# A change to a kernel

A Trainium2 kernel in raw Bass. Each change is traced through the code before it is run; then its result is given, and at the end why.

## The inputs

From the reference program:

~~~python
D_MODEL = 1024
BATCH = 1
SEQ = 1024
DEPTH = 2
DEC_BATCH = 8
DEC_SEQ = 16
PAST_LEN = 256
CHUNK = 64
HGRN_BLOCK = 16
N_AB = (DEPTH + 1) // 2
N_C = DEPTH // 2
H_A = 8
HD_A = 64
W_A = H_A * HD_A
LORA_W = 64
LORA_A = 64
LORA_G = 128
A_COLS = 3 * W_A + LORA_W + LORA_A + LORA_G
A_SPLITS = (W_A, 2 * W_A, 3 * W_A, 3 * W_A + LORA_W, 3 * W_A + LORA_W + LORA_A)
LNX_EPS = 64e-5
H_B = 16
HD_B = 64
W_B = H_B * HD_B
G_B = 2
N_B = 128
CONV_W = 4
XBC = W_B + 2 * G_B * N_B
B_COLS = W_B + XBC + H_B
IN_AB = A_COLS + B_COLS
MIX_AB = W_A + W_B
H_C = 8
DK_C = 128
DV_C = 128
W_C = H_C * DK_C
IN_C = 4 * W_C
D_FF = -(-8 * D_MODEL // (3 * 256)) * 256
kernel_name = 'rwkv7_mamba2_hgrn2_streaming_encoder_step'
~~~

The reference program's inputs, by name, type and shape:

~~~text
x_prompt: float32 [1, 1024, 1024]
x_sample: float32 [8, 16, 1024]
state_rwkv: float32 [8, 1, 8, 64, 64]
state_rwkv_shift: float32 [8, 1, 1792]
state_ssm: float32 [8, 1, 16, 64, 128]
state_conv: float32 [8, 1, 3, 1536]
state_hgrn: float32 [8, 1, 8, 128, 128]
c_prompt: float32 [1, 1024]
c_sample: float32 [8, 1024]
norm_mix_w: float32 [2, 1024]
norm_ffn_w: float32 [2, 1024]
norm_out_w: float32 [1024]
ada_w: float32 [2, 1024, 6144]
ada_b: float32 [2, 6144]
w_in_ab: float32 [1, 1024, 4368]
w_out_ab: float32 [1, 1536, 1024]
mu_a: float32 [1, 1792]
w0: float32 [1, 512]
w2: float32 [1, 64, 512]
a0: float32 [1, 512]
a2: float32 [1, 64, 512]
g2: float32 [1, 128, 512]
k_k: float32 [1, 512]
k_a: float32 [1, 512]
r_k: float32 [1, 8, 64]
lnx_w: float32 [1, 512]
lnx_b: float32 [1, 512]
conv_w: float32 [1, 4, 1536]
conv_b: float32 [1, 1536]
dt_bias: float32 [1, 16]
a_log: float32 [1, 16]
d_skip: float32 [1, 16]
norm_b_w: float32 [1, 1024]
w_in_c: float32 [1, 1024, 4096]
w_out_c: float32 [1, 1024, 1024]
lb_param: float32 [1, 1024]
norm_c_w: float32 [1, 1024]
w_gate: float32 [2, 1024, 2816]
w_up: float32 [2, 1024, 2816]
w_down: float32 [2, 2816, 1024]
~~~

## The kernel

This version passes the check below. Parts that the changes do not touch are left out, as marked.

~~~python
import math
from contextlib import ExitStack, contextmanager
import concourse.bass as bass
from concourse import mybir
F32 = mybir.dt.float32
F32R = mybir.dt.float32r
ACT = mybir.ActivationFunctionType
ALU = mybir.AluOpType
ds = bass.ds
P = 128
D = 1024
KD = D // P
TP = 1024
NS, LS = 8, 16
T = TP + NS * LS
SHIFTS = 10
NT = T // P
NTP = TP // P
CH = 384
# ... lines 20 to 31 left out
A_COLS = 1792
NA = A_COLS // P
JR, JK, JV, JWA, JG = 0, 4, 8, 12, 13
JZ, JX, JB, JC = 14, 22, 30, 32
XBC = 1536
NXBC = XBC // P
HB = 16
IN_AB = 4368
NAB = IN_AB // P
IN_C = 4096
NC_ = IN_C // P
HALO = 3
# ... lines 44 to 52 left out
def bc(ap, axis, n):
    ap = ap.unsqueeze(axis)
    shape = list(ap.shape)
# ... lines 56 to 66 left out
    def sb(self, name, shape, dt=F32):
        return self.ctx.enter_context(self.nc.sbuf_tensor(f"{self.name}_{name}", shape, dt))
# ... lines 69 to 76 left out
def prologue(nc, g, A):
    KS = 2
    PER = KD // KS
    with Phase(nc, "pro") as ph:
# ... lines 81 to 94 left out
        (step, params_in, cond_in, states_in, silu_done, cond_T, params_T, conv_T, first_out, x_T, x_out,
         pm_zero, k_done, rows_out, turned, mod_done, summed, squared) = ph.sems(
            "step params_in cond_in states_in silu_done cond_T params_T conv_T first_out x_T x_out "
# ... lines 98 to 115 left out
        def _(act):
# ... lines 117 to 123 left out
            nc.scalar.activation(sc_rows[:, :], c_rows[:, :], ACT.Silu).then_inc(silu_done, 1)
# ... lines 125 to 170 left out
        def _(dve):
# ... lines 172 to 186 left out
            nc.vector.tensor_copy(g.shiftT[:, :, :], pq[:, 0, 256:256 + NA * NS].rearrange("p (k s) -> p k s", s=NS)
                                  ).then_inc(first_out, 1)
            dve.wait_ge(conv_T, 1)
            nc.vector.tensor_copy(g.convT[:, :, :], pq[:, 1, 0:NXBC * NS * 3].rearrange("p (k s) -> p k s", s=NS * 3))
# ... lines 191 to 203 left out
        def _(pe):
# ... lines 205 to 219 left out
            pe.wait_ge(silu_done, 1)
# ... lines 221 to 233 left out
            for j in range(NA):
                ins = turn(pq[:, 0, 256 + j * NS:256 + (j + 1) * NS], shift_rows[:, j * P:(j + 1) * P], g.ident[0:NS, 0:NS])
            ins.then_inc(params_T, 1)
            for j in range(NXBC):
# ... lines 238 to 274 left out
class Later:
# ... lines 276 to 319 left out
    def take_rows(self, act, slot):
        if slot not in self.ended:
            return
        quad = self.ended[slot]
        act.wait_ge(self.step_done, (quad + 1) * KD)
        if quad:
            act.wait_ge(self.turned, quad)
        self.nc.scalar.copy(self.rows, self.acc).then_inc(self.rows_out, 1)
# ... lines 328 to 337 left out
class Ring:
# ... lines 339 to 347 left out
    def load(self, sp, s, u, kt, src, at, cols=P):
# ... lines 349 to 353 left out
        sp.dma_start(self.raw[:, u, 0:kt, 0:cols], src[:, :, ds(at, cols)]).then_inc(self.raw_in[u], 16)
# ... lines 355 to 365 left out
    def split_step(self, pool, s, u, kt, cols=P, by_half=False, others=False):
        nc = self.nc
        raw, wH, wL = (t[:, u, 0:kt, 0:cols] for t in (self.raw, self.wH, self.wL))
# ... lines 369 to 391 left out
    def multiply(self, pe, s, u, kt, xH, xL, before=None, rows=P, wide=False, by_half=False, ks=None, passed=None):
# ... lines 393 to 399 left out
        def parts(k, low):
            if before:
                before(k, low)
            if by_half and k == kt // 2 and not low:
# ... lines 404 to 407 left out
    def products(self, u, kt, ks, chunks, xH, xL, before=None, rows=P, wide=False, passed=None):
        def product(w, x, k, c):
            n = CH + (SHIFTS if wide and c == NCH - 1 else 0)
# ... lines 411 to 449 left out
def project_gates(nc, g, weights):
    n_pairs = NC_ // 2
    QUERY, FORGET, VALUE, GATE = range(4)
# ... lines 453 to 459 left out
    def kind(j, u):
        return ((FORGET, VALUE) if half <= j < half + HC else (QUERY, GATE))[u]
    with Phase(nc, "in_c") as ph:
# ... lines 463 to 467 left out
        free = g.xT[:, :, :].rearrange("p k c -> p (k c)")
# ... lines 469 to 483 left out
        def _(sp):
# ... lines 485 to 489 left out
            def to_pT(row, ap, signal):
                sp.dma_start(g.pT[row * P:(row + 1) * P, HALO:HALO + T], ap).then_inc(signal, 16)
# ... lines 492 to 508 left out
            for j in range(n_pairs):
# ... lines 510 to 515 left out
                if j == half + HC + 1:
# ... lines 517 to 519 left out
                    sp.dma_start(g.late_first[:, :, :],
                                 g.pT[3 * HC * P:5 * HC * P, HALO:HALO + P].rearrange("(j p) c -> p j c", p=P)
# ... lines 522 to 580 left out
        def _(act):
# ... lines 582 to 606 left out
            for j in range(1, n_pairs):
# ... lines 608 to 631 left out
                m.act_group(act, j, lambda act, j: room_free(act, 0, j), meanwhile)
# ... lines 633 to 636 left out
        def _(dve):
# ... lines 638 to 661 left out
            for j in range(1, n_pairs):
                if kind(j - 1, 1) == GATE:
# ... lines 664 to 676 left out
class GatedAdd:
# ... lines 678 to 681 left out
    def vector(self, dve, s, u, first, before, last):
# ... lines 683 to 685 left out
        two = 2 * CH
        for lo, hi, part, m in ((0, two, acc[:, u, 0:2, 0:CH], CH),
                                (two, TP, acc[:, u, 2:3, 0:TP - two], TP - two)):
# ... lines 689 to 695 left out
        nc.vector.tensor_tensor(self.tmp[:, u, :].rearrange("p (s t) -> p s t", t=LS),
                                acc[:, u, 2, TP - two:CH].rearrange("p (s t) -> p s t", t=LS),
# ... lines 698 to 709 left out
def mixer_out(nc, g, weights, parts, gate, name, following, states_out, x_in, room=None):
    parked = g.hidden
    kt = max(parts)
    with Phase(nc, name) as ph:
# ... lines 714 to 721 left out
        for i, n in enumerate(parts):
            table.append((sum(parts[:i]), n, i * half))
# ... lines 724 to 748 left out
        def _(pe):
            for k0, n, first in table:
                def before(k, low):
                    pe.wait_ge(lo_done if low else hi_done, k0 + k + 1)
# ... lines 753 to 799 left out
SLOTS = 4
B11, B21, T1, T2, B22, T3, T4 = range(7)
BX, BY, BZ, BV, BFAR1, BFAR2, BSUM = range(7)
class Mixed:
    def __init__(self, nc, g, ph, layer, which, groups, out1, out2, room, room2, tail=True, rstd=None, ms=None):
# ... lines 805 to 811 stand in the diff
        self.rstd = ph.sb("rstd", [P, T]) if rstd is None else rstd
        by_k = lambda ap: ap[:, 0:KD * NS * LS].rearrange("p (k c) -> p k c", c=NS * LS)
        self.ms = by_k(self.rstd if ms is None else ms)
        self.bias = ph.sb("bias", [P, 2, SHIFTS])
        self.acc = ph.ps("acc", [P, 8, BANK])
# ... lines 817 to 844 left out
    def low(self, pool, slot, src, hi, n, lo):
# ... lines 846 to 863 left out
    def samples_high(self, act):
        copy, at = self.nc.scalar.copy, CH - NS * LS
        act.wait_ge(self.ms_step, 1)
        copy(self.hH[:, :, at:CH], self.ms).then_inc(self.ms_step, 1)
        for a, n in ((CH, SEQS), (CH + SEQS, SHIFTS - SEQS)):
            copy(self.hH[:, :, a:a + n], self.sh[:, :, 0:n]).then_inc(self.ms_step, 1)
    def pool_first(self, pool):
        low, S = self.low, self.S
        pool.wait_ge(self.first_in, self.first)
        low(pool, 2, self.A11, self.a11_hi, 1, self.a11_lo)
        low(pool, 3, self.A12, self.a12_hi, 1, self.a12_lo)
        self.sums(pool, 0)
        low(pool, 0, self.A22, self.a22_hi, 1, self.a22_lo)
        low(pool, 1, self.A21, self.a21_hi, 1, self.a21_lo)
        low(pool, 2, S[:, 0], self.s1_hi, 1, self.s1_lo)
        low(pool, 3, S[:, 1], self.s2_hi, 1, self.s2_lo)
        self.differences(pool, 0)
        low(pool, 2, S[:, 1], self.s4_hi, 1, self.s4_lo)
        low(pool, 1, S[:, 0], self.s3_hi, 1, self.s3_lo)
    def pool_group(self, pool, j, meanwhile=None):
        low, S = self.low, self.S
        pool.wait_ge(self.raw1_in, 16 * j)
        low(pool, 2, self.A11, self.a11_hi, j + 1, self.a11_lo)
        if meanwhile:
            meanwhile()
        low(pool, 3, self.A12, self.a12_hi, j + 1, self.a12_lo)
        self.sums(pool, j)
        low(pool, 0, S[:, 0], self.s1_hi, j + 1, self.s1_lo)
        low(pool, 1, S[:, 1], self.s2_hi, j + 1, self.s2_lo)
        self.differences(pool, j)
        low(pool, 2, S[:, 1], self.s4_hi, j + 1, self.s4_lo)
        low(pool, 3, self.A22, self.a22_hi, j + 1, self.a22_lo)
        low(pool, 0, S[:, 0], self.s3_hi, j + 1, self.s3_lo)
        low(pool, 1, self.A21, self.a21_hi, j + 1, self.a21_lo)
    def product(self, slot, bank, x, start=True, stop=True, n=CH, before=None):
        for k in range(HALF):
            if before:
                before(k)
            for w, lows in ((self.WH, (0, 1)), (self.WL, (0,))):
                for low in lows:
                    ins = self.nc.tensor.matmul(self.acc[:, bank, 0:n], w[:, slot, k, :], x(low, k),
                                                start=start and k == 0 and w is self.WH and low == 0,
                                                stop=stop and k == HALF - 1 and w is self.WL, skip_group_check=True)
        return ins
    def mixed(self, slot, bank, which, **more):
        return self.product(slot, bank, lambda low, k: (self.BH, self.BL)[low][:, which, k, :], **more)
    def far(self, slot, bank, half, first, before=None):
        return self.product(slot, bank, lambda low, k: (self.hH, self.hL)[low][:, half * HALF + k, 0:CH + SHIFTS],
                            start=first, stop=not first, n=CH + SHIFTS, before=before)
# ... lines 913 to 922 left out
    def pe_first(self, pe):
        mixed, far = self.mixed, self.far
# ... lines 925 to 927 left out
        mixed(3, BY, B21, before=lambda k: pe.wait_ge(self.b_lo, HALF + k + 1)).then_inc(self.p2_mm, 1)
        pe.wait_ge(self.samples_ready, 1)
        far(2, BFAR1, 0, True, before=lambda k: pe.wait_ge(self.h_lo, k + 1)).then_inc(self.far1a_mm, 1)
        far(3, BFAR1, 1, False, before=lambda k: pe.wait_ge(self.h_lo, HALF + k + 1)).then_inc(self.far1_mm, 1)
        pe.wait_ge(self.a22_lo, 1)
        far(0, BFAR2, 1, True).then_inc(self.far2b_mm, 1)
        pe.wait_ge(self.a21_lo, 1)
        far(1, BFAR2, 0, False).then_inc(self.far2_mm, 1)
        self.token_sums(pe, 0)
        pe.wait_ge(self.s1_lo, 1)
        mixed(2, BZ, T1, before=lambda k: pe.wait_ge(self.t_lo, k // 2 + 1)).then_inc(self.p5_mm, 1)
# ... lines 939 to 944 left out
        mixed(2, BV, B22, before=lambda k: pe.wait_ge(self.b_lo, 2 * HALF + k + 1)).then_inc(self.p3_mm, 1)
        pe.wait_ge(self.c11_done, 1)
        mixed(0, BY, T4, before=lambda k: pe.wait_ge(self.t_lo, 5 + k // 2)).then_inc(self.p4_mm, 1)
# ... lines 948 to 950 left out
    def pe_group(self, pe, j, between=lambda n: None):
        mixed, far = self.mixed, self.far
        pe.wait_ge(self.a11_lo, j + 1)
        pe.wait_ge(self.far1_out, j)
        far(2, BFAR1, 0, True).then_inc(self.far1a_mm, 1)
# ... lines 956 to 958 left out
        far(3, BFAR1, 1, False).then_inc(self.far1_mm, 1)
# ... lines 960 to 974 left out
        far(3, BFAR2, 1, True).then_inc(self.far2b_mm, 1)
# ... lines 976 to 981 left out
        far(1, BFAR2, 0, False).then_inc(self.far2_mm, 1)
# ... lines 983 to 1004 left out
    def act_first(self, act):
        nc, g, high, S = self.nc, self.g, self.high, self.S
        def far_high(first):
            for k in range(first, first + HALF):
                self.scaled(self.hH[:, k, 0:TP - 2 * CH], g.xT[:, k, 2 * CH:TP], k, self.h_hi)
# ... lines 1010 to 1068 left out
    def act_group(self, act, j, free1, after_s2=None, after_s4=None, at_end=None):
        high, S = self.high, self.S
        act.wait_ge(self.p7_mm, j)
        act.wait_ge(self.s1_set, j + 1)
        high(0, S[:, 0], self.s1_hi)
        act.wait_ge(self.far2_mm, j)
        act.wait_ge(self.s2_set, j + 1)
        high(1, S[:, 1], self.s2_hi)
        if after_s2:
            after_s2()
        free1(act, j)
        self.take_p1(act, j)
        act.wait_ge(self.s4_set, j + 1)
        high(2, S[:, 1], self.s4_hi)
        if after_s4:
            after_s4()
        act.wait_ge(self.far1_mm, j + 1)
        act.wait_ge(self.p2_mm, j + 1)
        high(3, self.A22, self.a22_hi)
        act.wait_ge(self.p5_mm, j + 1)
        act.wait_ge(self.s3_set, j + 1)
        high(0, S[:, 0], self.s3_hi)
        self.take_u2(act, j)
        high(1, self.A21, self.a21_hi)
        if at_end:
            at_end()
# ... lines 1095 to 1112 left out
    def dve_first(self, dve):
# ... lines 1114 to 1120 left out
        tt(self.hL[:, :, at:CH], ms, self.hH[:, :, at:CH].bitcast(F32), ALU.subtract)
        for a, n in ((CH, SEQS), (CH + SEQS, SHIFTS - SEQS)):
            ins = tt(self.hL[:, :, a:a + n], self.sh[:, :, 0:n], self.hH[:, :, a:a + n].bitcast(F32), ALU.subtract)
        ins.then_inc(self.samples_ready, 1)
        for k in range(KD):
            dve.wait_ge(self.h_hi, k + 1)
            self.nc.vector.scalar_tensor_tensor(
                self.hL[:, k, 0:TP - 2 * CH], self.g.xT[:, k, 2 * CH:TP], self.sc[:, k, 0:1],
                self.hH[:, k, 0:TP - 2 * CH].bitcast(F32), ALU.mult, ALU.subtract).then_inc(self.h_lo, 1)
# ... lines 1130 to 1170 left out
    def take_far(self, dve, j, n):
# ... lines 1172 to 1175 left out
        self.nc.vector.tensor_copy(bias, self.acc[:, bank, CH:CH + SHIFTS]).then_inc(out_done, 1)
# ... lines 1177 to 1179 left out
class FirstMixed(Mixed):
# ... lines 1181 to 1190 left out
    def shift_part(self, slot, half, first):
        for k in range(HALF):
            for w, xs in ((self.WH, (self.hH, self.hL)), (self.WL, (self.hH,))):
                for x in xs:
                    ins = self.nc.tensor.matmul(self.acc[:, BFAR1, CH:CH + SHIFTS], w[:, slot, k, :],
                                                x[:, half * HALF + k, CH:CH + SHIFTS],
                                                start=first and k == 0 and w is self.WH and x is self.hH,
                                                stop=not first and k == HALF - 1 and w is self.WL, skip_group_check=True)
        return ins
    def far_tokens(self, pe, slot, half, first):
        return self.product(slot, BFAR1, lambda low, k: (self.hH, self.hL)[low][:, half * HALF + k, 0:CH], start=first,
                            stop=not first, before=lambda k: pe.wait_ge(self.h_lo, half * HALF + k + 1))
    def pe_first(self, pe):
        mixed, far, nc, g = self.mixed, self.far, self.nc, self.g
# ... lines 1205 to 1207 left out
        mixed(3, BY, B21, before=lambda k: pe.wait_ge(self.b_lo, HALF + k + 1)).then_inc(self.p2_mm, 1)
# ... lines 1209 to 1223 left out
        far(0, BFAR2, 1, True).then_inc(self.far2b_mm, 1)
        pe.wait_ge(self.a21_lo, 1)
        far(1, BFAR2, 0, False).then_inc(self.far2_mm, 1)
        self.token_sums(pe, 0)
        pe.wait_ge(self.s1_lo, 1)
        mixed(2, BZ, T1, before=lambda k: pe.wait_ge(self.t_lo, k // 2 + 1)).then_inc(self.p5_mm, 1)
# ... lines 1230 to 1235 left out
        mixed(2, BV, B22, before=lambda k: pe.wait_ge(self.b_lo, 2 * HALF + k + 1)).then_inc(self.p3_mm, 1)
        pe.wait_ge(self.c11_done, 1)
        mixed(0, BY, T4, before=lambda k: pe.wait_ge(self.t_lo, 5 + k // 2)).then_inc(self.p4_mm, 1)
# ... lines 1239 to 1241 left out
    def act_first(self, act):
        nc, g, high, S, at = self.nc, self.g, self.high, self.S, CH - NS * LS
        def far_high(first):
            for k in range(first, first + HALF):
                self.scaled(self.hH[:, k, 0:TP - 2 * CH], g.xT[:, k, 2 * CH:TP], k, self.h_hi)
# ... lines 1247 to 1261 left out
        nc.scalar.copy(self.hH[:, :, at:CH], self.ms).then_inc(self.ms_step, 1)
# ... lines 1263 to 1272 left out
        for a, n in ((CH, SEQS), (CH + SEQS, SHIFTS - SEQS)):
            ins = nc.scalar.copy(self.hH[:, :, a:a + n], self.sh[:, :, 0:n])
# ... lines 1275 to 1303 left out
    def dve_first(self, dve):
# ... lines 1305 to 1313 left out
        tt(self.hL[:, :, at:CH], ms, self.hH[:, :, at:CH].bitcast(F32), ALU.subtract).then_inc(self.ms_lo, 1)
        for k in range(KD):
            dve.wait_ge(self.h_hi, k + 1)
            nc.vector.scalar_tensor_tensor(
                self.hL[:, k, 0:TP - 2 * CH], g.xT[:, k, 2 * CH:TP], self.sc[:, k, 0:1],
                self.hH[:, k, 0:TP - 2 * CH].bitcast(F32), ALU.mult, ALU.subtract).then_inc(self.h_lo, 1)
# ... lines 1320 to 1325 left out
        for a, n in ((CH, SEQS), (CH + SEQS, SHIFTS - SEQS)):
            ins = tt(self.hL[:, :, a:a + n], self.sh[:, :, 0:n], self.hH[:, :, a:a + n].bitcast(F32), ALU.subtract)
# ... lines 1328 to 1341 left out
        self.low_of_difference(dve, T3, 3)
        dve.wait_ge(self.rstd_done, 1)
def project_mixers(nc, g, A):
    N, rest = NAB // 2, IN_AB % P
# ... lines 1346 to 1353 stand in the diff
        later = Later(nc, g, ph, acc[:, BSUM, :], acc[:, BSUM + 1, :], g.ada_rows, 3 * N, 6, g.spare[:, :])
        (parked, stored0, stored1, cleared, spare_free, small_in, masks, copied, biased, mixed_, taken, shifted, tap, conv_done,
         silu_done, rest_in, rest_hi, rest_lo, rest_mm, rest_out, rest_step, rest_taken) = ph.sems(
            "parked stored0 stored1 cleared spare_free small_in masks copied biased mixed tails_taken shifted tap conv_done "
            "silu_done rest_in rest_hi rest_lo rest_mm rest_out rest_step rest_taken")
        stored = (stored0, stored1)
        block = ph.block()
        ada = A["ada_w"].rearrange("l (k p) n -> p l k n", p=P)
# ... lines 1362 to 1373 stand in the diff
            else:
                m.out = m.middle[:, 0:two], g.spare[:, 0:two]
        @block.sync
        def _(sp):
            src = A["w_in_ab"][0].rearrange("(k p) n -> p k n", p=P)
            columns = lambda j, u: src[:, :, tile_at(j, u) * P:(tile_at(j, u) + 1) * P]
# ... lines 1380 to 1388 stand in the diff
            m.load2(sp, 0, columns(0, 1))
            for i, k in enumerate(range(KD // 2, KD, 2)):
                sp.dma_start(m.rooms[i], ada[:, 0, k:k + 2, 0:D]).then_inc(g.shift_in, 16)
            for k in range(KD):
# ... lines 1393 to 1395 left out
            for j in range(1, N):
                if j == 1:
                    sp.wait_ge(spare_free, 1)
                later.load(sp, ada, 3 * j - 1)
                store(2 * j - 2)
                later.load(sp, ada, 3 * j)
# ... lines 1402 to 1404 left out
                else:
                    sp.wait_ge(m.s3_set, N)
                    sp.dma_start(g.raw[:, 0, :, 0:rest], src[:, :, NAB * P:IN_AB]).then_inc(rest_in, 16)
                later.load(sp, ada, 3 * j + 1)
                if j + 1 < N:
                    m.load2(sp, j + 1, columns(j + 1, 1))
            sp.wait_ge(later.step_done, later.n)
            for sem in stored:
                sp.wait_ge(sem, 16 * NA // 2)
            columns_, w2, g2 = first_of_rwkv(g)
            sp.dma_start(columns_, columns_of(g, 0, NA, 0)).then_inc(g.columns_in, 16)
# ... lines 1416 to 1421 left out
            sp.dma_start(g.pT[NAB * P:IN_AB, HALO:HALO + T], rest_cols).then_inc(rest_out, 16)
# ... lines 1423 to 1426 left out
        def _(pool):
# ... lines 1428 to 1473 left out
            for h in range(2):
                pool.wait_ge(rest_hi, h + 1)
                nc.gpsimd.tensor_tensor(m.WL[:, 2 + h, :, 0:rest], g.raw[:, 0, h * HALF:(h + 1) * HALF, 0:rest],
                                        m.WH[:, 2 + h, :, 0:rest].bitcast(F32), ALU.subtract).then_inc(rest_lo, 1)
            pool.wait_ge(small_in, 64)
        @block.tensor
        def _(pe):
            m.pe_first(pe)
            for j in range(1, N):
                m.pe_group(pe, j, lambda n: later.multiply(pe, 3 * j + n))
            pe.wait_ge(rest_lo, 2)
            far = lambda low, k: (m.hH, m.hL)[low][:, k, :]
            block_of = lambda which: lambda low, k: (m.BH, m.BL)[low][:, which, k % HALF, :]
            of_chunk = (((block_of(B11),), (block_of(B21),)), ((block_of(B11), block_of(T1)), (block_of(B22),)), ((far,), (far,)))
            for c, halves in enumerate(of_chunk):
                bank, n = REST_BANKS[c], CH + (SHIFTS if c == NCH - 1 else 0)
                pe.wait_ge((m.c12_done, m.far1_out, m.u3_copied)[c], N)
                for h, xs in enumerate(halves):
                    for x in xs:
                        for w, low in ((m.WH, 0), (m.WH, 1), (m.WL, 0)):
                            for k in range(HALF):
                                ins = nc.tensor.matmul(acc[0:rest, bank, 0:n], w[:, 2 + h, k, 0:rest], x(low, h * HALF + k),
                                                       start=h == 0 and k == 0 and x is xs[0] and w is m.WH and low == 0,
                                                       stop=h == 1 and k == HALF - 1 and w is m.WL, skip_group_check=True)
                ins.then_inc(rest_mm, 1)
        @block.scalar
# ... lines 1500 to 1509 stand in the diff
                act.wait_ge((m.far1_added, m.far2_added)[u], j + 1)
                if n in GATE:
                    nc.scalar.activation(out[:, u, 0:TP], out[:, u, 0:TP], ACT.Silu, bias=bias[:, u, 0:1])
                    nc.scalar.activation(out[:, u, TP:T], out[:, u, TP:T], ACT.Silu).then_inc(biased, 1)
                    return
                before = seq(cols[:, u], HALO + TP)[:, :, 0:HALO]
                if n in RWKV:
                    copy(before[:, :, HALO - 1], g.shiftT[:, n, :]).then_inc(copied, 1)
                else:
                    copy(before, g.convT[:, n - JX, :].rearrange("p (s c) -> p s c", c=TAIL)).then_inc(copied, 1)
# ... lines 1520 to 1530 stand in the diff
                nc.scalar.activation(samples(out[:, u]), seq(work[:, u], HALO + TP)[:, :, 0:LS], ACT.Silu,
                                     bias=g.colB[:, at:at + 1]).then_inc(silu_done, 1)
            def take_u3(j):
                sums_at(j)
                place_free(j, 1)
                m.take_u3(act, j)
# ... lines 1537 to 1547 stand in the diff
                    later.take_rows(act, 3 * j + 1)
                if j > 1:
                    m.act_ahead(act, j)
                    add_bias_of(j - 1, 0)
                    take_u3(j - 1)
                    m.act_second(act, j)
                else:
                    take_u3(0)
                    m.act_second(act, 1)
                    add_bias_of(0, 0)
# ... lines 1558 to 1564 stand in the diff
                copy(m.WH[:, 2 + h, :, 0:rest], g.raw[:, 0, h * HALF:(h + 1) * HALF, 0:rest]).then_inc(rest_hi, 1)
            act.wait_ge(m.p3_mm, N)
            rest_high(0)
            take_u3(N - 1)
            act.wait_ge(m.p4_mm, N)
            rest_high(1)
            add_bias_of(N - 1, 1)
        @block.vector
        def _(dve):
            tt, stt = nc.vector.tensor_tensor, nc.vector.scalar_tensor_tensor
            rstd = m.rstd
            def far_of(j, u):
                bank, out_done, added = ((BFAR1, m.far1_out, m.far1_added), (BFAR2, m.far2_out, m.far2_added))[u]
# ... lines 1578 to 1590 stand in the diff
                       rstd[:, TP:T].rearrange("p (s t) -> p s t", t=LS), ALU.mult)
                nc.vector.tensor_copy(bias[:, u, :], acc[:, bank, CH:CH + SHIFTS]).then_inc(out_done, 1)
                dve.wait_ge(out_done, j + 1)
                tt(v, v, bc(bias[:, u, 1:SEQS], 2, LS), ALU.add).then_inc(added, 1)
            def first_far(u):
                bank, out_done = ((BFAR1, m.far1_out), (BFAR2, m.far2_out))[u]
                dve.wait_ge((m.far1_mm, m.far2_mm)[u], 1)
                tt(first_far_room(u), acc[:, bank, 0:CH], rstd[:, two:T], ALU.mult)
                nc.vector.tensor_copy(bias[:, u, :], acc[:, bank, CH:CH + SHIFTS]).then_inc(out_done, 1)
            def first_far_room(u):
                return g.spare[:, two + u * CH:two + (u + 1) * CH]
            def place_first(u):
                room, far = m.out[u], first_far_room(u)
                dve.wait_ge((m.far1_out, m.far2_out)[u], 1)
                dve.wait_ge((m.c12_done, m.c21_done)[u], 1)
                nc.vector.tensor_copy(cols[:, u, HALO + two:HALO + TP], far[:, 0:TP - two])
                tt(seq(cols[:, u], HALO + TP)[:, :, HALO:], far[:, TP - two:CH].rearrange("p (s t) -> p s t", t=LS),
                   bc(bias[:, u, 1:SEQS], 2, LS), ALU.add).then_inc((m.far1_added, m.far2_added)[u], 1)
                tt(cols[:, u, HALO:HALO + two], room, rstd[:, 0:two], ALU.mult).then_inc((m.near1, m.near2)[u], 1)
            def sums2(j):
                v = m.out[1]
                dve.wait_ge(m.u3_copied, j + 1)
                tt(v[:, CH:two], v[:, 0:CH], acc[:, BZ, 0:CH], ALU.add).then_inc(m.c22_done, 1)
                dve.wait_ge(m.p4_mm, j + 1)
                tt(v[:, 0:CH], v[:, 0:CH], acc[:, BY, 0:CH], ALU.add).then_inc(m.c21_done, 1)
            def weigh2(j):
                dve.wait_ge(m.c21_done, j + 1)
                tt(m.out[1], m.out[1], rstd[:, 0:two], ALU.mult).then_inc(m.near2, 1)
            def tails(p):
                u = p % 2
                v = cols[:, u, TP:TP + SEQS * (HALO + LS)].rearrange("p (s c) -> p s c", c=HALO + LS)[:, :, 0:TAIL]
                nc.vector.tensor_copy(g.tails[:, sequence[p], :].rearrange("p (s c) -> p s c", c=TAIL), v).then_inc(taken, 1)
            def mix(p):
# ... lines 1624 to 1658 stand in the diff
            later.zero()
            dve.wait_ge(m.t_lo, 6)
            first_far(0)
            m.add_c12(dve, 0)
            first_far(1)
            sums2(0)
            dve.wait_ge(parked, 16 * KD)
            nc.vector.memset(cols, 0.0).then_inc(cleared, 1)
# ... lines 1667 to 1674 left out
            for j in range(1, N):
                finish(2 * j - 1)
                sums_at(j)
                later.take_mod(dve, 3 * j - 1)
                far_of(j, 0)
                m.add_c11(dve, j)
                later.take_mod(dve, 3 * j)
                m.add_c12(dve, j)
                m.weigh1(dve, j)
                finish(2 * j)
                later.take_mod(dve, 3 * j + 1)
                sums2(j)
# ... lines 1687 to 1693 stand in the diff
                         ALU.mult)
            nc.vector.tensor_copy(rest_bias, acc[0:rest, REST_BANKS[2], CH:CH + SHIFTS]).then_inc(rest_step, 1)
            dve.wait_ge(rest_step, 1)
            nc.vector.tensor_scalar(rest_cols[:, 0:TP], rest_cols[:, 0:TP], rest_bias[:, 0:1], None, ALU.add)
            v = samples(rest_cols)
            tt(v, v, bc(rest_bias[:, 1:SEQS], 2, LS), ALU.add).then_inc(rest_taken, 1)
def ffn(nc, g, A, layer, following=None):
    parts = (2, 4, 4, 4, 4, 4)
    N = KF
    first_k = [sum(parts[:p]) for p in range(len(parts))]
    part_with = [p for p, n in enumerate(parts) for _ in range(n)]
    n_down = KD * len(parts)
    with Phase(nc, f"ffn{layer}") as ph:
# ... lines 1707 to 1713 left out
        silu_done, multiplied, hidden_done, stored = ph.sems("silu_done multiplied hidden_done stored")
# ... lines 1715 to 1720 left out
        two = 2 * CH
# ... lines 1722 to 1789 left out
        def _(pe):
# ... lines 1791 to 1793 left out
            for i in range(n_down):
                p, n = part_of(i)
                slot, u, kt = down_slot(i), i % 2, parts[p]
                pair, third = down_banks[u]
# ... lines 1798 to 1808 left out
                for k in range(kt):
                    if n == 0:
                        pe.wait_ge(u_lo, first_k[p] + k + 1)
                    for w, xs in ((m.WH, (uH, uL)), (m.WL, (uH,))):
                        for c in range(NCH):
                            for x in xs:
                                ins = nc.tensor.matmul(acc[:, pair + c if c < 2 else third, 0:CH], w[:, slot, k, :],
# ... lines 1816 to 1819 left out
        def _(act):
            def silu(j):
# ... lines 1822 to 1824 left out
                nc.scalar.activation(gated[:, TP:T], gated[:, TP:T], ACT.Silu).then_inc(silu_done, 1)
# ... lines 1826 to 1840 left out
            for j in range(1, N):
# ... lines 1842 to 1851 left out
                m.act_group(act, j, lambda act, j: act.wait_ge(hidden_done, j))
# ... lines 1853 to 1858 left out
        def _(dve):
            tt, stt = nc.vector.tensor_tensor, nc.vector.scalar_tensor_tensor
            def multiply(j):
                dve.wait_ge(silu_done, j + 1)
# ... lines 1863 to 1873 left out
            def add_tile(i):
                p, n = part_of(i)
                u, last = i % 2, p == len(parts) - 1
                pair, third = down_banks[u]
                dve.wait_ge(down_mm, i + 1)
                xs = g.xT[:, n, 0:two].rearrange("p (c n) -> p c n", n=CH)
                stt(xs, acc[:, pair:pair + 2, 0:CH], gate[:, n, 0:1], xs, ALU.mult, ALU.add)
                stt(g.xT[:, n, two:TP], acc[:, third, 0:TP - two], gate[:, n, 0:1], g.xT[:, n, two:TP], ALU.mult, ALU.add)
# ... lines 1882 to 1885 left out
                tt(by_seq(tmp[:, u, :]), by_seq(acc[:, third, TP - two:CH]), bc(gate[:, n, 1:SEQS], 2, LS), ALU.mult
# ... lines 1887 to 1983 left out
def first_of_rwkv(g):
    n = NA * P
# ... lines 1986 to 2013 left out
def rwkv_tiles(nc, g, A, S, S_samples):
    with Phase(nc, "rwkv") as ph:
# ... lines 2016 to 2026 left out
        columns = first_columns, carve(NA, P)
# ... lines 2028 to 2035 left out
        n_first = NA * P + 2 * WA
# ... lines 2037 to 2088 left out
        def _(sp):
            src = g.pT[0:NA * P, :].rearrange("(j p) c -> p j c", p=P)
# ... lines 2091 to 2093 left out
            for u in range(1, NT):
                if u >= 2:
                    sp.wait_ge(tok_mm, u - 1)
                sp.dma_start(columns[u % 2][:, :, :], src[:, :, HALO + u * P:HALO + (u + 1) * P]).then_inc(loaded[u % 2], 16)
# ... lines 2098 to 2785 left out
def between(nc, g, A, rw_S, rw_S_samples, early, decays, shift_out, conv_out):
    with Phase(nc, "between") as ph:
# ... lines 2788 to 2816 left out
        def _(sp):
            sp.dma_start(dt_raw, g.pT[NAB * P:NAB * P + HB, HALO:HALO + T]).then_inc(dt_in, 16)
# ... lines 2819 to 2871 left out
        def _(pe):
            mm, turn = nc.tensor.matmul, nc.tensor.transpose
            def pieces(first, last):
                for i in range(first, last):
# ... lines 2876 to 2882 left out
                    elif i < N_SHIFT:
                        b = i
                        for j in range(4 * b, min(4 * b + 4, NA)):
                            last_ = g.tails[:, j, :].rearrange("p (s c) -> p s c", c=TAIL)[:, :, TAIL - 1]
                            ins = turn(po[0:SEQS, i % 4, (j % 4) * P:(j % 4 + 1) * P], last_, g.ident[:, :])
                    else:
                        b = i - N_SHIFT
                        for j in range(4 * b, 4 * b + 4):
                            ins = turn(po[0:SEQS * TAIL, i % 4, (j % 4) * P:(j % 4 + 1) * P], g.tails[:, JX + j, :],
# ... lines 2892 to 2920 left out
def first_mixers_of(nc, g, A, rwkv_out, shift_out, conv_out, ssm_out):
    with ExitStack() as outer:
# ... lines 2923 to 2929 left out
        xbc = keep("mb_xbc", [P, 2, NXBC, P])
# ... lines 2931 to 2934 left out
        def early(sp, sequences):
            if sequences[0] == 0:
                sp.dma_start(xbc[:, 0, :, :], columns_of(g, JX, NAB, 0)).then_inc(first_x, 16)
                sp.dma_start(xbc[:, 1, :, :], columns_of(g, JX, NAB, 1)).then_inc(second_x, 16)
                sp.dma_start(zt[:, :, :], columns_of(g, JZ, JX, 0)).then_inc(first_z, 16)
# ... lines 2940 to 2945 left out
def columns_of(g, j0, j1, t):
    at = slice(HALO + t * P, HALO + (t + 1) * P)
    return g.pT[j0 * P:j1 * P, :].rearrange("(j p) c -> p j c", p=P)[:, :, at]
def mamba_tiles(nc, g, A, S, S_samples, decays, shared, xbc, zt, early, firsts, states_in, rwkv_out, ssm_out, following):
    with Phase(nc, "mamba") as ph:
# ... lines 2951 to 2991 left out
        def _(sp):
# ... lines 2993 to 2999 left out
            for u in range(1, NT):
                if u >= 2:
                    sp.wait_ge(skip_done, u - 1)
                    sp.wait_ge(inter_mm, u - 1)
                    sp.dma_start(xbc[:, u % 2, :, :], columns_of(g, JX, NAB, u)).then_inc(x_in[u % 2], 16)
                sp.wait_ge(yz_done, u)
                sp.dma_start(zt[:, :, :], columns_of(g, JZ, JX, u)).then_inc(z_in, 16)
# ... lines 3007 to 3018 left out
        def _(act):
# ... lines 3020 to 3054 left out
            def take_rows(i):
                act.wait_ge(last_T, i + 1)
                if 3 <= i < NS:
                    act.wait_ge(stored[row_of(i)], 16 * (i // 3))
                for half in range(2):
                    nc.scalar.copy(rows_of(i)[:, half * BANK:(half + 1) * BANK], bank[:, (6 if i else 0) + half, :]
                                   ).then_inc(last_out, 1)
            for t in range(-1, NT + 1):
# ... lines 3063 to 3067 left out
                if t == LAST:
                    take_rows(0)
# ... lines 3070 to 3083 left out
            for i in range(1, SEQS):
                take_rows(i)
# ... lines 3086 to 3384 left out
def hgrn(nc, g, A, out_p, out_s, following):
    with Phase(nc, "hgrn") as ph:
# ... lines 3387 to 3390 left out
        late, far_room = g.late, ph.sb("far", [P, P])
# ... lines 3392 to 3395 left out
        S = arr("S", 2)
# ... lines 3397 to 3404 left out
        far, mask_e = far_room[:, :], g.row_half
# ... lines 3406 to 3424 left out
        two = lambda ap, i: ap[:, 4 * i:4 * i + 4, :].rearrange("p h c -> p (h c)")
        pair = lambda b: bank[:, b:b + 2, :].rearrange("p a c -> p (a c)")
# ... lines 3427 to 3450 left out
        def _(sp):
            src = g.pT[0:5 * HC * P, :].rearrange("(j p) c -> p j c", p=P)
            for u in range(NT):
                cols = slice(u * P + HALO, u * P + HALO + P)
# ... lines 3455 to 3457 left out
                if u:
                    sp.dma_start(late[:, 0:2 * HC, :], src[:, 3 * HC:5 * HC, cols]).then_inc(late_in, 16)
# ... lines 3460 to 3464 left out
                sp.dma_start(kqg[:, u % 2, 0:2 * HC], src[:, 0:2 * HC, cols]).then_inc(loaded[u % 2], 16)
                if u >= 2:
                    sp.wait_ge(out_done, u - 1)
                sp.dma_start(gate[:, u % 2], src[:, 2 * HC:3 * HC, cols]).then_inc(gate_in[u % 2], 16)
# ... lines 3469 to 3492 left out
        def _(act):
# ... lines 3494 to 3512 left out
            def take_lf(u):
                act.wait_ge(lfT, u + 1)
                copy(flat(lf_tok[:, 0]), pair(0)).then_inc(lf_out, 1)
            def take_v(u):
                act.wait_ge(vT, u + 1)
                copy(flat(v_tok[:, u % 2]), pair(2)).then_inc(v_out, 1)
            def take_k(t):
                act.wait_ge(kT, t + 1)
                copy(flat(k_tok[:, :, :]), pair(6)).then_inc(k_out, 1)
            def take_o(c):
# ... lines 3523 to 3525 left out
                copy(flat(o_[:, :, :]), pair(6)).then_inc(o_done, 1)
# ... lines 3527 to 3529 left out
            def norm(c):
                act.wait_ge(ss_mm, c + 1)
                nc.scalar.activation(flat(rs[:, :, :]), pair(4), ACT.Ln, bias=g.eps[:, 1:2], scale=1.0 / P).then_inc(var1, 1)
# ... lines 3533 to 3542 left out
            for t in range(-1, NT + 1):
# ... lines 3544 to 3560 left out
                if t == LAST:
                    act.wait_ge(inter_mm, HC)
                    act.wait_ge(dec_done, NT)
                    copy(flat(inter), pair(0)).then_inc(inter_out, 1)
# ... lines 3565 to 3571 left out
        def _(pool):
            nc.gpsimd.tensor_copy(sums_r[:, 0:11, :], g.sums).then_inc(sums_set, 1)
            nc.gpsimd.tensor_copy(sums_r[:, 11, :], g.sums[:, 2 + LEVELS.index(8), :]).then_inc(sums_set, 1)
            nc.gpsimd.memset(far, 1.0).then_inc(far_set, 1)
# ... lines 3576 to 3593 left out
        def _(dve):
            tt, stt = nc.vector.tensor_tensor, nc.vector.scalar_tensor_tensor
            nc.vector.memset(S[:, 0, :, :], 0.0).then_inc(S_done, 1)
            def low_part(u):
                dve.wait_ge(lf_out, u + 1)
                tt(flat(lf_tok[:, 1]), pair(0), flat(lf_tok[:, 0]).bitcast(F32), ALU.subtract).then_inc(lf_low, 1)
# ... lines 3600 to 3654 left out
            def far_scores(t):
# ... lines 3656 to 3658 left out
                take(4, far).then_inc(att_far, 1)
# ... lines 3660 to 3924 left out
    def sb(name, shape):
        return ctx.enter_context(nc.sbuf_tensor(name, shape, F32))
# ... lines 3927 to 3946 left out
    def sb(name, shape):
        return ctx.enter_context(nc.sbuf_tensor(name, shape, F32))
    g.free = g.xT[:, :, :].rearrange("p k c -> p (k c)")
# ... lines 3950 to 3955 left out
    g.cols, g.work = place(2, TP + SEQS * (HALO + LS)), place(2, HALO + TP + NS * (HALO + LS))
    g.projected, g.ada_rows = place(2, T), place(GW)
    g.reset = place(4 * P)
    g.ones64, g.before, g.notafter, g.after, g.notafter128, g.after128 = (place(P) for _ in range(6))
# ... lines 3960 to 3986 left out
        free = g.xT[:, :, :].rearrange("p k c -> p (k c)")
# ... lines 3988 to 4026 left out
~~~

## The check

Each version is built for the chip and then run in the instruction-level simulator with its race detector on. The run must end, and the outputs must be finite and agree with the reference within bounds. A version can fail by a data race, a semaphore race, a deadlock, NaN or inf, wrong values, a read of memory that it has not written, or a refusal by the build. The simulator fills memory that was never written with NaN and refuses most reads of bytes that still belong to an earlier tile.

## Change 1, to the kernel above

~~~diff
--- before.py
+++ after.py
@@ -805,7 +805,7 @@
         self.nc, self.g, self.N, self.out, self.tail, self.sq = nc, g, groups, (out1, out2), tail, room2[:, 0:T]
         self.first_in, self.first = g.first_in, 16 * g.firsts
         self.BH, self.BL = (ph.sb(n, [P, 7, HALF, CH], F32R) for n in ("BH", "BL"))
-        self.hH, self.hL = (ph.sb(n, [P, KD, CH + SHIFTS], F32R) for n in ("hH", "hL"))
+        self.hH, self.hL = (ph.sb(n, [P, KD, CH + SHIFTS + 2], F32R) for n in ("hH", "hL"))
         self.WH, self.WL = (ph.sb(n, [P, SLOTS, HALF, P], F32R) for n in ("WH", "WL"))
         self.S = ph.sb("S", [P, 2, HALF, P])
         self.diffs = [r.rearrange("p (k c) -> p k c", c=CH) for r in (room, room2)]
@@ -1346,8 +1346,11 @@
     LONG = HALO + TP + NS * (HALO + LS)
     OUT = LONG - HALO
     RWKV, GATE, XBC_ = range(0, NA), range(JZ, JX), range(JX, NAB)
-    sequence = list(RWKV) + list(XBC_) + list(GATE)
-    two, first_gate = 2 * CH, NA + NXBC
+    plain = NA - (NXBC - len(GATE))
+    sequence = list(RWKV)[:plain] + [n for pair in zip(XBC_, list(RWKV)[plain:] + list(GATE)) for n in pair]
+    two = 2 * CH
+    count_to = lambda tiles, p: sum(n in tiles for n in sequence[:p])
+    not_gate = list(RWKV) + list(XBC_)
     with Phase(nc, "in_ab") as ph:
         m = FirstMixed(nc, g, ph, N)
         acc, bias, cols, work, out = m.acc, m.bias, g.cols, g.work, g.projected
@@ -1362,12 +1365,15 @@
         seq = lambda ap, at: ap[:, at:at + NS * (HALO + LS)].rearrange("p (s c) -> p s c", c=HALO + LS)
         samples = lambda ap: ap[:, TP:T].rearrange("p (s t) -> p s t", t=LS)
         tile_at = lambda j, u: sequence[2 * j + u]
-        gate_pair = lambda j: 2 * j >= first_gate
+        is_gate = lambda j, u: tile_at(j, u) in GATE
+        def taken_before(p):
+            before = [q for q in range(p % 2, p, 2) if sequence[q] in not_gate]
+            return count_to(not_gate, before[-1] + 1) if before else 0
         first_rooms = g.spare[:, 0:T], m.middle
         REST_BANKS = (BV, BFAR1, BX)
-        rest_cols, rest_bias = cols[0:rest, 1, 0:T], work[0:rest, 1, 0:SHIFTS]
+        rest_cols, rest_bias = cols[0:rest, 1, 0:T], cols[0:rest, 1, T:T + SHIFTS]
         def near_of(j, u):
-            return (out[:, u, 0:two] if gate_pair(j) else cols[:, u, HALO:HALO + two])
+            return (out[:, u, 0:two] if is_gate(j, u) else cols[:, u, HALO:HALO + two])
         def sums_at(j):
             if j:
                 m.out = near_of(j, 0), near_of(j, 1)
@@ -1380,9 +1386,9 @@
             def store(p):
                 n, u = sequence[p], p % 2
                 if n in RWKV:
-                    sp.wait_ge(mixed_, p + 1)
+                    sp.wait_ge(mixed_, count_to(RWKV, p + 1))
                 elif n in XBC_:
-                    sp.wait_ge(silu_done, p - NA + 1)
+                    sp.wait_ge(silu_done, count_to(XBC_, p + 1))
                 else:
                     sp.wait_ge(biased, p + 1)
                 sp.dma_start(g.pT[n * P:(n + 1) * P, HALO:HALO + T], out[:, u, :]).then_inc(stored[u], 16)
@@ -1500,10 +1506,10 @@
         def _(act):
             copy = nc.scalar.copy
             def place_free(j, u):
-                if gate_pair(j):
+                if is_gate(j, u):
                     act.wait_ge(stored[u], 16 * j)
                 elif j:
-                    act.wait_ge(taken, 2 * (j - 1) + u + 1)
+                    act.wait_ge(taken, taken_before(2 * j + u))
             def add_bias_of(j, u):
                 n, p = tile_at(j, u), 2 * j + u
                 act.wait_ge((m.near1, m.near2)[u], j + 1)
@@ -1520,11 +1526,11 @@
                 v = cols[:, u, HALO:HALO + TP]
                 nc.scalar.activation(v, v, ACT.Identity, bias=bias[:, u, 0:1]).then_inc(biased, 1)
             def put(p):
-                if not NA <= p < first_gate:
+                n, u = sequence[p], p % 2
+                if n not in XBC_:
                     return
-                n, u = sequence[p], p % 2
                 i = n - JX
-                act.wait_ge(conv_done, i + 1)
+                act.wait_ge(conv_done, count_to(XBC_, p + 1))
                 act.wait_ge(stored[u], 16 * (p // 2))
                 at = ROW_B["conv_b"] + i
                 nc.scalar.activation(out[:, u, 0:TP], work[:, u, 0:TP], ACT.Silu, bias=g.colB[:, at:at + 1])
@@ -1537,11 +1543,10 @@
             sums_at(0)
             m.act_first(act)
             for j in range(1, N):
-                def after_s2():
+                def after_s4():
                     add_bias_of(j - 1, 1)
                     put(2 * j - 2)
                     later.take_rows(act, 3 * j - 1)
-                def after_s4():
                     later.take_rows(act, 3 * j)
                 def at_end():
                     put(2 * j - 1)
@@ -1558,7 +1563,7 @@
                 def free1(act, j):
                     sums_at(j)
                     place_free(j, 0)
-                m.act_group(act, j, free1, after_s2, after_s4, at_end)
+                m.act_group(act, j, free1, None, after_s4, at_end)
             add_bias_of(N - 1, 0)
             act.wait_ge(rest_in, 16)
             def rest_high(h):
@@ -1578,13 +1583,13 @@
                 dve.wait_ge((m.far1_mm, m.far2_mm)[u], j + 1)
                 if j:
                     dve.wait_ge(biased, 2 * (j - 1) + u + 1)
-                if gate_pair(j):
+                if is_gate(j, u):
                     dve.wait_ge(stored[u], 16 * j)
                     tt(out[:, u, two:T], acc[:, bank, 0:CH], rstd[:, two:T], ALU.mult)
                     v = samples(out[:, u])
                 else:
                     if j:
-                        dve.wait_ge(taken, 2 * (j - 1) + u + 1)
+                        dve.wait_ge(taken, taken_before(2 * j + u))
                     v = seq(cols[:, u], HALO + TP)[:, :, HALO:]
                     tt(cols[:, u, HALO + two:HALO + TP], acc[:, bank, 0:TP - two], rstd[:, two:TP], ALU.mult)
                     tt(v, acc[:, bank, TP - two:CH].rearrange("p (s t) -> p s t", t=LS),
@@ -1624,35 +1629,35 @@
                 n, u = sequence[p], p % 2
                 if p >= 2:
                     dve.wait_ge(stored[u], 16 * (p // 2))
-                    dve.wait_ge(mixed_, p - 1)
+                    dve.wait_ge(mixed_, count_to(RWKV, p - 1))
                 tt(work[:, u, HALO:LONG], cols[:, u, HALO - 1:LONG - 1], cols[:, u, HALO:LONG], ALU.subtract
                    ).then_inc(shifted, 1)
-                dve.wait_ge(shifted, p + 1)
+                dve.wait_ge(shifted, count_to(RWKV, p + 1))
                 mu = g.colB[:, ROW_B["mu_a"] + n:ROW_B["mu_a"] + n + 1]
                 stt(out[:, u, 0:TP], work[:, u, HALO:HALO + TP], mu, cols[:, u, HALO:HALO + TP], ALU.mult, ALU.add)
                 stt(samples(out[:, u]), seq(work[:, u], HALO + TP)[:, :, HALO:], mu,
                     seq(cols[:, u], HALO + TP)[:, :, HALO:], ALU.mult, ALU.add).then_inc(mixed_, 1)
             def convolve(p):
-                i, u = sequence[p] - JX, p % 2
-                if i >= 2:
-                    dve.wait_ge(silu_done, i - 1)
+                i, u, nth = sequence[p] - JX, p % 2, count_to(XBC_, p)
+                if sequence[p - 2] in XBC_:
+                    dve.wait_ge(silu_done, count_to(XBC_, p - 1))
                 else:
-                    dve.wait_ge(mixed_, NA)
+                    dve.wait_ge(mixed_, count_to(RWKV, p - 1))
                 for k in range(4):
                     at = ROW_B["conv_w"] + k * NXBC + i
                     w, x = g.colB[:, at:at + 1], cols[:, u, k:k + OUT]
                     if k == 0:
                         nc.vector.tensor_scalar(work[:, u, 0:OUT], x, w, None, ALU.mult).then_inc(tap, 1)
                         continue
-                    dve.wait_ge(tap, 3 * i + k)
+                    dve.wait_ge(tap, 3 * nth + k)
                     stt(work[:, u, 0:OUT], x, w, work[:, u, 0:OUT], ALU.mult, ALU.add).then_inc(
                         tap if k < 3 else conv_done, 1)
             def finish(p):
-                if p >= first_gate:
+                if sequence[p] in GATE:
                     return
-                dve.wait_ge(copied, p + 1)
+                dve.wait_ge(copied, count_to(not_gate, p + 1))
                 dve.wait_ge(biased, p + 1)
-                mix(p) if p < NA else convolve(p)
+                mix(p) if sequence[p] in RWKV else convolve(p)
                 tails(p)
             sums_at(0)
             m.dve_first(dve)
@@ -1687,7 +1692,6 @@
                 weigh2(j)
                 far_of(j, 1)
             later.take_mod(dve, 3 * N - 1)
-            dve.wait_ge(silu_done, NXBC)
             for c in range(NCH):
                 dve.wait_ge(rest_mm, c + 1)
                 tt(rest_cols[:, c * CH:(c + 1) * CH], acc[0:rest, REST_BANKS[c], 0:CH], rstd[0:rest, c * CH:(c + 1) * CH],
~~~

### Trace

1. The hunks, in order.
- `hH`, `hL`: row width grows from `CH + SHIFTS` = 394 to 396 fp32.
- `sequence` is reordered; `first_gate` goes; `plain`, `count_to` and `not_gate` arrive.
- `gate_pair(j)` becomes `is_gate(j, u)`; `taken_before` is new; `rest_bias` moves from `work` to `cols[0:rest, 1, T:T + SHIFTS]`; `near_of` chooses per half.
- `store`: the thresholds on `mixed_` and `silu_done` become counts.
- `place_free`: gate test and `taken` threshold.
- `put`: test by tile kind; `conv_done` threshold.
- `after_s2`'s body moves into `after_s4`; `act_group` gets `None` for `after_s2`.
- `far_of`: gate test, `taken` threshold.
- `mix`, `convolve`, `finish`: thresholds and kind tests.
- The final `dve.wait_ge(silu_done, NXBC)` is removed.

2. The new order. NA = 14, GATE = 14..21 (8 tiles), XBC_ = 22..33 (12 tiles), N = 34 // 2 = 17, plain = 14 - (12 - 8) = 10. Positions 0..9 hold RWKV 0..9. From 10 on, every even p holds an XBC tile: p = 10 + 2i holds 22 + i, so p = 32 holds 33. Odd p = 11, 13, 15, 17 hold RWKV 10..13, and odd p = 19..33 hold the gates. The total is 34, as required. In the old order p = 26..33 were gates, so the last pair was two gates; now it is XBC and gate.

3. Widths. Each of `hH` and `hL` gains 8 * 2 * 4 = 64 bytes per partition, 128 in all. Printed users slice `CH:CH + SHIFTS` or `0:CH`; `far` in the rest product takes `m.hH[:, k, :]`. Does that full-row slice matter? `m.hH[:, k, :]` is now 396 wide, while the output is `acc[0:rest, bank, 0:n]` with n = 394 at c = 2. Are the operand's width and the output's width then unequal, with columns 394..395 unwritten? On the printed lines, yes: `x(low, h * HALF + k)` is passed whole, and no printed line writes those columns (`a` runs CH to CH + SHIFTS). This is a second suspect: a 396-column moving operand against a 394-column output. Whether the builder refuses this mismatch is not shown; it is kept open for the ranking.

4. `rest_bias`. `cols` has TP + SEQS * 19 columns per half. SEQS is on an unprinted line, but `bc(bias[:, u, 1:SEQS], 2, LS)` against eight sequences gives 9, so 1195 columns; T + SHIFTS = 1162 fits. Who last uses `cols[:, 1]`? `tails(17)`, on the Vector engine. `far_of(16, 0)` waits for `taken_before(32)`: last even non-gate q = 30, positions 0..30 less gates 19..29 (six) = 25, which includes p = 17. The reuse closes.

5. Counts in `mix` and `convolve`. p = 10: `sequence[8]` is RWKV, and `count_to(RWKV, 9)` = 9, which is `mix(8)`, the last user of `work[:, 0]`. p = 12: `silu_done` ≥ 1, from `put(10)`. `tap` is awaited at 3 * nth + k, with nth earlier convolutions giving three increments each. p = 11: `mixed_` ≥ 10, `shifted` ≥ 11, `stored[1]` ≥ 80. p = 17: `mixed_` ≥ 13, `shifted` ≥ 14. All agree with their increments.

6. Does the unchanged `sp.wait_ge(sem, 16 * NA // 2)`, 112 on each, still cover the RWKV stores? Tile 13 is now the ninth store on `stored[1]`, needing 144, while `columns_of(g, 0, NA, 0)` reads it back. The Trainium skill says queue order does not order two DMAs, so a semaphore must. Trip j = 16 has `store(30)`, which waits for `silu_done` ≥ 11, incremented by `put(30)`. On ACT that stands after `add_bias_of(15, 1)`, which waits for `far2_added` ≥ 16. The Vector engine reaches that increment in `far_of(15, 1)` only after `dve.wait_ge(stored[u], 16 * j)` = 240. That chain orders the store of p = 17 before the read.

7. The moved ACT calls. In trip j, `free1` now precedes `add_bias_of(j - 1, 1)`. Can `place_free(j, 0)` depend on it? `taken_before(2j)` counts up to p = 2j - 2, whose `tails` are in the Vector engine's trip j - 1, before `finish(2j - 1)`. There is no cycle there. `take_rows(3j - 1)` now comes after `take_p1` and `high(2, ...)`; whether PE's `between` step sits before p1 is on left-out lines and is not guessed.

8. `put`, trip by trip. Its calls are `put(2 * j - 2)` in `after_s4` and `put(2 * j - 1)` in `at_end`, for j = 1..16. First trip: p = 0 and 1, both return. j = 6: p = 10, the first SiLU; p = 11 returns. Last, j = 16: p = 30 and p = 31. So XBC positions 10, 12, ..., 30 are served: eleven calls, `silu_done` reaches 11.

9. Who serves p = 32? After the loop ACT does `add_bias_of(N - 1, 0)`, `rest_high(0)`, `take_u3(N - 1)`, `rest_high(1)`, `add_bias_of(N - 1, 1)`, then `@block.vector` follows. These lines are contiguous on the page, and no `put(2 * N - 2)` is among them. The old order needed none, since p = 32 was a gate.
On the Vector engine `finish(32)` in trip 16 does run: `biased` ≥ 33 comes from `add_bias_of(16, 0)`, whose `near1` is set by `weigh1` before it. The convolution ends and `conv_done` reaches 12, but nothing consumes it.

10. Who waits for the twelfth SiLU? `store(32)` does `sp.wait_ge(silu_done, count_to(XBC_, p + 1))` = 12. The in-loop `store(2 * j - 2)` stops at p = 30; the call for p = 32 lies in the left-out lines, but the passing version had to store that gate, and none of the diff removes it. With 11 increments in all, SP never passes that wait, so the queue stops and the phase cannot end. The removed `dve.wait_ge(silu_done, NXBC)` would have hung likewise; its removal frees only the Vector engine.

11. Weighing. The missing twelfth `put` is certain on every schedule: SP waits for 12 and gets 11. The 396-wide operand of step 3 could be refused at build or read two unwritten columns, but the printed lines do not show how the builder treats the extra width. The reordered counts, `rest_bias` and the read-back close. The forecast is a hang on `silu_done`, with a build refusal over the rest product's width as the rival.

Verdict before the run: it deadlocks (chance of passing: 4 in 100).

### Result

The version was refused by the build.

~~~text
AssertionError: matmul output free dimension mismatch: expected 396 (rhs free dimension), but got 394
  line 4028, in kernel: build(nc, aps, outs)
  line 3982, in build: project_mixers(nc, g, A)
  line 1485, in project_mixers: @block.tensor
  line 1501, in _: ins = nc.tensor.matmul(acc[0:rest, bank, 0:n], w[:, 2 + h, k, 0:rest], x(low, h * HALF + k),
~~~

## Trying a fix

Step 3 named this refusal: 396 is the row width that `far` passes whole, 394 the output's `n`. Slicing `far` to `CH + SHIFTS` keeps the widened rows. Steps 9 and 10 found a second fault behind it, the absent `put(2 * N - 2)`; it is added after the last bias.

~~~diff
--- before.py
+++ after.py
@@ -1489,5 +1489,5 @@
                 m.pe_group(pe, j, lambda n: later.multiply(pe, 3 * j + n))
             pe.wait_ge(rest_lo, 2)
-            far = lambda low, k: (m.hH, m.hL)[low][:, k, :]
+            far = lambda low, k: (m.hH, m.hL)[low][:, k, 0:CH + SHIFTS]
             block_of = lambda which: lambda low, k: (m.BH, m.BL)[low][:, which, k % HALF, :]
             of_chunk = (((block_of(B11),), (block_of(B21),)), ((block_of(B11), block_of(T1)), (block_of(B22),)), ((far,), (far,)))
@@ -1575,4 +1575,5 @@
             rest_high(1)
             add_bias_of(N - 1, 1)
+            put(2 * N - 2)
         @block.vector
         def _(dve):
~~~

Both widths become 394, and no product reads the two unwritten columns. The added `put` finds `conv_done` at 12, because `finish(32)` precedes the `far2_added` that `add_bias_of(N - 1, 1)` awaits, and `stored[0]` reaches 256 through `store(30)`; `silu_done` then reaches 12. The remaining risk is the move into `after_s4`, whose order against the left-out `between` steps is not shown, and SBUF room in later phases. A pass is more likely than not. Chance of passing: 69 in 100.

The patched version passed the check.

The run confirms the patch, which was not run on a chip, as a cure for the refused shape; it gives up no part of the change. Slice and added `put` ran together, so the hang from the absent `put` was never run alone. That fault rests partly on the left-out `store(32)`. "no product reads the two unwritten columns" is shown for printed products only.

## Why change 1 failed

A matmul without a packed mode, such as this one, gives one output column per moving column, as the message asserts and as `lhsT.T @ rhs` in the Trainium skill, page "TensorE: Matmul & The Clock Gate", implies. Before the change the bare `:` was safe only because the tensor's own width equalled `n`. Behind it stands a second rule: a wait for a count needs increments that add up to it, and every XBC tile needs its `put`. The old order, ending in gates, needed none after the loop.

On a chip. The build refuses this version, so no program exists and nothing reaches a chip.

The trace in hindsight. Step 3 had the fault and left it open with "Whether the builder refuses this mismatch is not shown". The product's definition shows that the two widths cannot agree; that the build refuses them is shown only by the message. Step 3's list of slices is also incomplete: the printed method `far` takes `0:CH + SHIFTS`, and other users take narrower parts. Step 11 ranked in the wrong order, since the hang of steps 9 and 10 needs a program and none was built.

The printed calls of `put` give eleven increments against twelve, but step 10 relied on an unprinted `store(32)`. The patched version supplies the twelfth and passes, which fits the count without proving it.

Step 7 left the moved `take_rows(act, 3 * j - 1)` open. The patched version keeps it in `after_s4` and passes, so the move does not deadlock there.

To carry over. When a buffer's row is padded, look for every reader that takes it with a bare `:` and compare its width with the other operands of that instruction. In raw Bass, rank a proven shape mismatch at build above any hang, since there the hang needs a program.
